# A change to a kernel

A Trainium2 kernel in raw Bass. Each change is traced through the code before it is run; then its result is given, and at the end why.

## The inputs

From the reference program:

~~~python
D_MODEL = 1024
BATCH = 1
SEQ = 256
DEPTH = 2
EPS = 1e-6
GRID_W = 64
D_MIX = D_MODEL
HEAD_DIM = 64
ATT_HEADS = (D_MIX // 2) // HEAD_DIM
ATT_KV_HEADS = 2
ATT_GROUP = ATT_HEADS // ATT_KV_HEADS
ATT_WIDTH = ATT_HEADS * HEAD_DIM
KV_WIDTH = ATT_KV_HEADS * HEAD_DIM
ATT_SCALE = HEAD_DIM ** -0.5
Q_BLOCK = 128
ROPE_THETA = 10000.0
ROPE_AXIS_DIM = HEAD_DIM // 2
HGRN_WIDTH = D_MIX // 4
HGRN_DK = 64
HGRN_DV = 64
HGRN_HEADS = HGRN_WIDTH // HGRN_DV
HGRN_CHUNK = 16
CONV_WIDTH = D_MIX - ATT_WIDTH - HGRN_WIDTH
CONV_KERNEL = 31
CONV_PAD = (CONV_KERNEL - 1) // 2
D_FF = 4 * D_MODEL
IN_COLS = ATT_WIDTH + 2 * KV_WIDTH + 5 * HGRN_WIDTH + 2 * CONV_WIDTH
N_A_LAYERS = DEPTH // 2
N_B_LAYERS = DEPTH - N_A_LAYERS
DN_ALPHA = (2.0 * DEPTH) ** 0.25
DN_BETA = (8.0 * DEPTH) ** -0.25
LN_EPS = 1e-5
HEAD_NORM_EPS = 1e-6
MIX_WIDTH = D_MODEL
MEM_LEN = 256
MEM_HEADS = 4
MEM_HEAD_DIM = D_MODEL // 16
MEM_WIDTH = MEM_HEADS * MEM_HEAD_DIM
GLA_HEADS = 4
GLA_GATE_RANK = 16
def setup_inputs(seed=0):
    out = dict(first_inputs(seed))
    for name, value in second_inputs(seed + 1).items():
        if name != "x":
            out[name + "_2"] = value
    return out
def setup_inputs(seed=0):
    import zlib
    import numpy as np
    out = dict(_drawn_inputs(seed))
    spreads = {}
    factors = {'q_norm': 5.952,
     'k_norm': 6.797,
     'conv_ln_b': 4.442,
     'a_b_gate_2': 8.0,
     'a_norm_g_2': 21.918}
    for name, (base, spread) in spreads.items():
        noise = np.random.default_rng([zlib.crc32(name.encode()), seed]).standard_normal(out[name].shape)
        drawn = base * np.exp(spread * noise) if base else spread * noise
        out[name] = jnp.asarray(drawn.astype(out[name].dtype))
    for name, factor in factors.items():
        out[name] = (out[name] * factor).astype(out[name].dtype)
    return out
~~~

## The kernel

This version passes the check below. Parts that the changes do not touch are left out, as marked.

~~~python
from contextlib import ExitStack
import numpy as np
import concourse.bass as bass
from concourse import mybir
F32 = mybir.dt.float32
BF16 = mybir.dt.bfloat16
F32R = mybir.dt.float32r
I32 = mybir.dt.int32
U32 = mybir.dt.uint32
ALU = mybir.AluOpType
ACT = mybir.ActivationFunctionType
AX = mybir.AxisListType
P = 128
TOK = 256
TT = TOK // P
D = 1024
KT = D // P
DEPTH = 2
HP = 2048
SLOTS = 4
HEAD = 64
EPS = 1e-6
LN_EPS = 1e-5
# ... lines 24 to 35 left out
DN_ALPHA = (2.0 * DEPTH) ** 0.25
NEG = -1.0e30
KEYS = 128
# ... lines 39 to 42 left out
PAIRS = KEYS // 2
AHEAD = 32
UNIT = 4
UNITS = TOK // UNIT
# ... lines 47 to 58 left out
N_IN, N_OUT, N_UP, N_DOWN = 10, 4, 16, 16
N_FIRST = [N_IN + N_OUT + 1 + N_UP + N_DOWN + (1 if l == 0 else 0) for l in range(DEPTH)]
N_MIX2, N_WQ, N_DENSE, N_SHARED = [11, 10], 8, 2 * PAIRS, 6
# ... lines 62 to 66 left out
HP_DENSE = [HP_SECOND[l] + N_MIX2[l] + N_OUT2[l] + N_WQ for l in range(DEPTH)]
# ... lines 68 to 92 left out
        self.eng, self.own, self.count = eng, own, {}
    def mark(self, ins, s=None, n=1):
        s = self.own if s is None else s
        self.count[s.name] = self.count.get(s.name, 0) + n
        ins.then_inc(s, n)
        return self.count[s.name]
    def step(self, ins, s=None):
        s = self.own if s is None else s
        self.eng.wait_ge(s, self.mark(ins, s))
def build(nc, stream, x_in, mem_in, const_in, par_in, lb_in, par2_in, wg2_in, mask_in, lev_in, rows_in, sk_in, out):
    ctx = ExitStack()
    with ctx:
        sems = {}
        def sem(name):
            if name not in sems:
                sems[name] = ctx.enter_context(nc.semaphore(name))
            return sems[name]
        cursor = [(nc.sbuf_base + 63) // 64 * 64]
        end = nc.sbuf_usable_end // 64 * 64
        def at(name, shape, dt=F32, off=None):
            size = int(np.prod(shape[1:])) * (2 if dt == BF16 else 4)
            o = cursor[0] if off is None else off
            if off is None:
                cursor[0] += (size + 63) // 64 * 64
            assert o + size <= end, (name, o + size, end)
            return nc.alloc_sbuf_tensor_at(name, list(shape), dt, offset=o)
        RAW = at("raw", [P, SLOTS, HP])
        HI = [at(f"hi{i}", [P, HP], F32R) for i in range(SLOTS)]
        LO = [at(f"lo{i}", [P, HP], F32R) for i in range(SLOTS)]
        XH = at("xh", [P, KT, TOK], F32R)
        XL = at("xl", [P, KT, TOK], F32R)
        cst0 = cursor[0]
        CST = at("cst", [P, N_CONST])
        SMALL = at("small", [P, 112])
        X = at("x", [P, TT, D])
        mix0 = cursor[0]
# ... lines 129 to 153 left out
        r1 = cursor[0]
        QK2 = at("qk2", [P, 5, TOK])
# ... lines 156 to 162 stand in the diff
        MEMH = at("memh", [P, KT, TOK], F32R, off=mix0 + 40960)
        MEML = at("meml", [P, KT, TOK], F32R, off=mix0 + 49152)
        KVM = [at(f"kvm{i}", [P, 512], off=mix0 + (57344 if i < 3 else 8192)) for i in range(N_MEM)]
        HH = at("hh", [P, 32, TOK], F32R, off=mix0)
# ... lines 167 to 173 stand in the diff
            return CST[:, a:b]
# ... lines 175 to 182 left out
        ROWS = at("rows", [P, 2, D])
# ... lines 184 to 258 left out
        AH = [at(f"ah{i}", [P, 512], F32R) for i in range(2)]
        AL = [at(f"al{i}", [P, 512], F32R) for i in range(2)]
# ... lines 261 to 268 left out
        PS = [ctx.enter_context(nc.psum_tensor(f"lin{i}", [P, 512], F32)) for i in range(4)]
        M = [ctx.enter_context(nc.psum_tensor(f"m{i}", [P, 512], F32)) for i in range(4)]
# ... lines 271 to 275 left out
        bank_free = [sem(f"bank_free{i}") for i in range(4)]
        hi_ready, lo_ready, hp_used = sem("hi_ready"), sem("lo_ready"), sem("hp_used")
# ... lines 278 to 285 left out
        def evicted(eng, i, it=0):
            eng.wait_ge(bank_free[i % 4], reads_before(i) + 1 + it)
        block = ctx.enter_context(nc.Block())
        @block.sync
        def _(sp):
            sp.dma_start(X[:], x_in.rearrange("(t p) d -> p t d", p=P)).then_inc(sem("x_loaded"), 16)
            for i in range(SLOTS):
                if i == 1:
                    sp.wait_ge(sem("x_loaded"), 16)
                sp.dma_start(RAW[:, i, :], stream[i]).then_inc(raw_loaded[i], 16)
            rounds = N_HP // SLOTS
            with sp.Fori(1, rounds) as g:
                for i in range(SLOTS):
                    sp.wait_ge(lo_ready, g * SLOTS + (i + 1 - SLOTS))
                    sp.dma_start(RAW[:, i, :], stream[g * SLOTS + i]).then_inc(raw_loaded[i], 16)
# ... lines 301 to 309 stand in the diff
                c = 16 + 8 * (n % 4)
                act.wait_ge(sem("nb_ready"), g + 1)
# ... lines 312 to 337 left out
        def attention_act(act, a, g0, heads, scale, dst, part, PM=PM, PT=PT, between=lambda n: None, panel=lambda n: None):
# ... lines 339 to 364 left out
        def _(act):
            a = Steps(act, sem("act_step"))
            nxt = [0]
            def hi(i, it=0):
                act.wait_ge(raw_loaded[i % SLOTS], 16 * (i // SLOTS + 1) + it * 16)
                if i >= SLOTS:
                    act.wait_ge(hp_used, i + 1 - SLOTS + it * SLOTS)
                act.activation(HI[i % SLOTS][:], RAW[:, i % SLOTS, :], ACT.Copy).then_inc(hi_ready, 1)
# ... lines 373 to 376 left out
            def xh_evict(inst, gain=None):
                for kp in range(4):
                    act.wait_ge(sem("t_done"), 4 * inst + kp + 1)
                    if gain is None:
                        ins = act.activation(flat(XH[:, 2 * kp:2 * kp + 2, :]), M[kp][:], ACT.Copy)
                    else:
                        act.activation(XH[:, 2 * kp, :], M[kp][:, 0:256], ACT.Copy, scale=gain(2 * kp))
                        ins = act.activation(XH[:, 2 * kp + 1, :], M[kp][:, 256:512], ACT.Copy, scale=gain(2 * kp + 1))
                    a.mark(ins, sem("xh_ready"))
            def rstd(out_, in_, n, eps, signal=None):
                a.step(act.activation(out_, in_, ACT.Ln, scale=1.0 / n, bias=eps))
                a.step(act.activation(out_, out_, ACT.Exp, scale=-0.5), signal)
# ... lines 389 to 398 stand in the diff
            act.preload_act_table_set("natural_log_exp_and_others")
            act.wait_ge(sem("lb_shifted"), 1)
            a.step(act.activation(LBS[:, 0:8], LBS[:, 0:8], ACT.Exp), sem("lb_exp"))
            def mem_evict(g):
                i = HP_MEM[g]
                act.wait_ge(hp_used, i + 1)
                act.activation(KVM[g][:], PS[i % 4][:], ACT.Copy).then_inc(bank_free[i % 4], 1)
                evicted(act, i)
                act.dma_start(mem_scr[g // 2][:, 512 * (g % 2):512 * (g % 2) + 512], KVM[g][:]).then_inc(sem("kvm_stored"), 16)
# ... lines 408 to 417 stand in the diff
                else:
                    hi_to(h0 + 3)
                    act.wait_ge(hp_used, h0)
# ... lines 421 to 425 left out
                def diags(n0, n1):
                    for n in range(n0, n1):
# ... lines 428 to 430 left out
                        a.mark(act.activation(DG[:, n % DIAGS, :], cst("ident"), ACT.Copy, scale=par(l, "cw", n)), sem("diag_ready"))
                def qk_rstd(j):
                    n = 512 if j < 2 else 256
                    act.wait_ge(sem("qss_done"), 3 * l + j + 1)
                    rstd(flat(QK3[:])[:, 512 * j:512 * j + n], M[2][:, 0:n], HEAD, EPS, sem("qrs_ready"))
                for u in range(N_IN):
                    hi_to(h0 + u + 4)
                    i = h0 + u
                    act.wait_ge(hp_used, i + 1)
# ... lines 440 to 470 left out
                rstd(TB[:], M[3][:], HEAD, EPS, sem("hrs_ready"))
# ... lines 472 to 474 left out
                def conv_silu(n):
                    if n == 4:
                        act.wait_ge(sem("cvar_done"), l + 1)
                        rstd(XX[:, 1, 0:256], PS[1][:, 256:512], 256, EPS, sem("crs_ready"))
# ... lines 479 to 482 left out
                    elif n == 6:
                        act.wait_ge(sem("mix_ready"), l + 1)
                        a.mark(act.activation(flat(XH[:, 4:8, :]), flat(MIXF[:, 4:8, :]), ACT.Copy), sem("mixh_ready"))
                eight_heads_act(act, a, l, more_diags, conv_silu)
                a.step(act.activation(flat(XH[:, 0:4, :]), flat(MIXF[:, 0:4, :]), ACT.Copy), sem("mixh_ready"))
                if l == 0:
                    for kp in range(4):
                        act.wait_ge(sem("mt_done"), kp + 1)
# ... lines 491 to 499 stand in the diff
                hi_to(h1 + 3)
                with act.Fori(0, N_UP // 4) as it:
                    for u in range(4):
                        hi(h1 + u + 3, it)
                        act.wait_ge(hp_used, h1 + u + 1 + it * 4)
                        act.wait_ge(sem("hid_ready"), 16 * l + u + 1 + it * 4)
                        act.activation(RB[:, u % 2, :], PS[(h1 + u) % 4][:], ACT.Relu).then_inc(bank_free[(h1 + u) % 4], 1)
                        evicted(act, h1 + u, it)
                        act.activation(flat(HH[:, bass.ds(it * 8 + 2 * u, 2), :]), RB[:, u % 2, :],
                                       ACT.Square).then_inc(sem("sq_ready"), 1)
                nxt[0] = h1 + N_UP + 3
# ... lines 511 to 517 stand in the diff
                    act.dma_start(dst_, src_).then_inc(sem(f"mix_loaded{l}"), 16)
                hi_to(HP_SHARED + 2 if l > 0 else s0 + 3)
                xh_evict(4 + 2 * l)
                if l > 0:
                    for u in range(N_SHARED):
                        hi_to(HP_SHARED + u + 4)
                        i = HP_SHARED + u
                        act.wait_ge(hp_used, i + 1)
# ... lines 526 to 530 left out
                        ins.then_inc(bank_free[i % 4], 1)
                def mixing_panel(u):
                    hi_to(s0 + u + 4)
                    i = s0 + u
                    act.wait_ge(hp_used, i + 1)
# ... lines 536 to 596 left out
                else:
# ... lines 598 to 604 left out
                    for n in range(2 * SLOT_H):
                        act.wait_ge(sem("dnb_ready"), n + 1)
                        c = 48 + 2 * (n % 2)
                        a.mark(act.activation(S3[:, n % 2, :], S3[:, n % 2, :], ACT.Exp, scale=KEYS ** -0.5, bias=SMALL[:, c:c + 1],
                                              accum_out=SMALL[:, c + 1:c + 2]), sem("dexp_ready"))
# ... lines 610 to 615 left out
                    act.wait_ge(sem("do_ready"), SLOT_H)
                    mix_high(SLOT_H - 1, SLOT_H)
# ... lines 618 to 629 stand in the diff
                xh_evict(5 + 2 * l)
                if l == 0:
                    mem_evict(3)
                for u in range(N_WQ):
                    hi_to(w0 + u + 4)
                    i = w0 + u
                    act.wait_ge(hp_used, i + 1)
                    act.activation(flat(QP[:, 2 * u:2 * u + 2, :]), PS[i % 4][:], ACT.Copy).then_inc(bank_free[i % 4], 1)
# ... lines 638 to 640 left out
                d0 = w0 + N_WQ
                t0, s00 = UNITS * l, PAIRS * l
                def gelu(s):
                    act.wait_ge(hp_used, d0 + u_at(s) + 1)
                    if s >= AHEAD:
                        act.wait_ge(sem("al_ready"), s00 + s - AHEAD + 1)
# ... lines 647 to 649 left out
                    act.activation(H[:, s % AHEAD, :], PS[s % 4][:], ACT.Gelu).then_inc(sem("ge_ready"), 1)
                def act_high(s):
                    act.wait_ge(sem("a_ready"), s00 + s + 1)
                    if s >= 2:
                        act.wait_ge(hp_used, d0 + v_at(s - 2) + 1)
# ... lines 655 to 688 left out
                for s in range(PAIRS):
# ... lines 690 to 694 left out
                    if s < PAIRS - AHEAD:
                        hi(i + 4)
                        gelu(AHEAD + s)
                    if s == PAIRS - 16:
                        act.wait_ge(sem("al_ready"), s00 + s)
                        act.dma_start(X[:], x_scr).then_inc(sem("x_back"), 16)
# ... lines 701 to 708 stand in the diff
                c = 16 + 8 * (n % 4)
                dve.wait_ge(sem("sc_done"), 8 * l + n + 1)
                v.step(dve.tensor_reduce(SMALL[:, c:c + 2], SB[n % 3][:].rearrange("p (q k) -> p q k", q=2), AX.X, ALU.max))
                v.step(dve.tensor_scalar(SMALL[:, c + 2:c + 4], SMALL[:, c:c + 2], -scale, None, ALU.mult), sem("nb_ready"))
# ... lines 713 to 726 left out
        def attention_dve(dve, v, g0, heads, scale, PM=PM, between=lambda n: None):
            def head_max(n):
# ... lines 729 to 732 left out
                v.step(dve.tensor_scalar(SMALL[:, c + 2:c + 4], SMALL[:, c:c + 2], -scale, None, ALU.mult), sem("nb_ready"))
# ... lines 734 to 748 left out
        def _(dve):
            v = Steps(dve, sem("dve_step"))
            nxt = [0]
            def lo(i, it=0):
                dve.wait_ge(hi_ready, i + 1 + it * 4)
                dve.tensor_tensor(LO[i % SLOTS][:], RAW[:, i % SLOTS, :], HI[i % SLOTS][:].bitcast(F32), ALU.subtract).then_inc(lo_ready, 1)
            def lo_to(n):
                while nxt[0] < min(n, N_HP):
                    lo(nxt[0])
                    nxt[0] += 1
            def xl_evict(inst, gain=None):
                for kp in range(4):
                    dve.wait_ge(sem("xh_ready"), 4 * inst + kp + 1)
                    hi_ = XH[:, 2 * kp:2 * kp + 2, :].bitcast(F32)
                    if gain is None:
                        ins = dve.tensor_tensor(flat(XL[:, 2 * kp:2 * kp + 2, :]), M[kp][:], flat(hi_), ALU.subtract)
                    else:
                        for j in range(2):
# ... lines 767 to 787 stand in the diff
            v.step(dve.tensor_tensor(LBS[:, 4:8], LBS[:, 4:8], LBS[:, 8:12], ALU.subtract), sem("lb_shifted"))
            dve.wait_ge(sem("lb_exp"), 1)
            v.step(dve.tensor_tensor(LBS[:, 8:12], LBS[:, 0:4], LBS[:, 4:8], ALU.add))
# ... lines 791 to 794 left out
            lb4 = [LB[:, l, :, :, 0].rearrange("p a b -> p a b") for l in range(DEPTH)]
            p4 = [LBS[:, 4 * l:4 * l + 4].rearrange("p (a b) -> p a b", b=2) for l in range(DEPTH)]
            for l in range(DEPTH):
                v.step(dve.tensor_tensor(lb4[l], p4[l], p4[0], ALU.subtract))
                v.step(dve.tensor_scalar(LB[:, l, :, :, 1], lb4[l], -1.0, 1.0, ALU.mult, ALU.add))
# ... lines 800 to 807 stand in the diff
                for d in range(2):
                    dve.wait_ge(sem("gates_ready"), 3 * l + d + 1)
                    parts = [(slice(256 * ht, 256 * ht + 256), LB[:, l, d, ht, 0:1], LB[:, l, d, ht, 1:2]) for ht in range(2)]
                    for c, lb, om in parts:
                        v.mark(dve.tensor_scalar(KS[:, d, c], E[:, d, c], -1.0, 1.0, ALU.mult, ALU.add))
                    for c, lb, om in parts:
                        v.mark(dve.tensor_scalar(F[:, d, c], E[:, d, c], om, lb, ALU.mult, ALU.add))
                    dve.wait_ge(sem("dve_step"), v.count["dve_step"])
# ... lines 816 to 821 left out
                v.mark(dve.tensor_tensor(ACC[:], KS[:, 0, :], KS[:, 1, :], ALU.add), sem("ksum_ready"))
                lo_to(h0 + 7)
                def step(st):
                    dve.wait_ge(sem("hsc_done"), 2 * (STEPS * l + st + 1))
                    if st == 1:
                        dve.wait_ge(sem("lev_loaded"), 16)
                    if st >= 2:
                        dve.wait_ge(sem("hval_done"), 2 * (STEPS * l + st - 1))
                    for j in range(2):
                        sc, ss = M[j][:], SS[:, st % 2, j, :]
                        if st == 0:
                            ins = dve.tensor_tensor(ss.rearrange("p (h i) -> p h i", i=P), sc.rearrange("p (h i) -> p h i", i=P),
                                                    cst("ident").unsqueeze(1).to_broadcast([P, 4, P]), ALU.mult)
                        elif st <= LEVELS:
                            ins = dve.tensor_tensor(ss.rearrange("p (d h i) -> p d h i", d=2, i=64), sc.rearrange("p (d h i) -> p d h i", d=2, i=64),
                                                    LEV[:, st - 1, :, :].unsqueeze(2).to_broadcast([P, 2, 4, 64]), ALU.mult)
                        else:
                            ins = dve.tensor_copy(ss, sc)
                        v.mark(ins, sem("hsm_ready"))
                    if not 1 <= st <= LEVELS:
                        return
                    n = st - 1
                    m, blocks = 1 << n, 2 * TOK >> st
                    for d in range(2):
                        tot = F[:, d, :] if n == 0 else TOT[(n - 1) % 2][:, d, 0:2 * TOK >> n]
                        tot = tot.rearrange("p (b s) -> p b s", s=2)
                        dve.wait_ge(sem("qs_ready"), 2 * ((LEVELS + 1) * l + n) + d + 1)
                        if st < LEVELS:
                            v.mark(dve.tensor_tensor(TOT[n % 2][:, d, 0:blocks], tot[:, :, 0], tot[:, :, 1], ALU.mult))
                        for t, side in ((KS, d), (QS, 1 - d)):
                            x = halves(t[:, d, :], m)[:, :, side, :]
                            ins = dve.tensor_tensor(x, x, tot[:, :, 1 - side].unsqueeze(2).to_broadcast([P, blocks, m]), ALU.mult)
                        v.mark(ins, sem("qs_ready"))
# ... lines 855 to 883 left out
                dve.wait_ge(sem("dve_step"), v.count["dve_step"])
# ... lines 885 to 927 left out
                if l == 0:
                    for kp in range(4):
# ... lines 930 to 938 stand in the diff
                    for u in range(4):
                        lo(h1 + u + 3, it)
                        dve.wait_ge(bank_free[(h1 + u) % 4], reads_before(h1 + u) + 1 + it)
                        dve.tensor_tensor(SQ[:], RB[:, u % 2, :], RB[:, u % 2, :], ALU.mult).then_inc(sem("hsq2"), 1)
                        dve.wait_ge(sem("hsq2"), 16 * l + u + 1 + it * 4)
                        dve.wait_ge(sem("sq_ready"), 16 * l + u + 1 + it * 4)
# ... lines 945 to 947 left out
                        dve.wait_ge(sem("hid_ready"), 16 * l + u + 3 + it * 4)
                        if u == 3:
                            dve.wait_ge(sem("kvm_stored"), 16 * (2 * l + 1))
# ... lines 951 to 971 stand in the diff
                v.step(ins)
# ... lines 973 to 979 left out
                for g in range(groups):
# ... lines 981 to 987 stand in the diff
                lo_to(HP_SHARED + 2 if l > 0 else s0 + 3)
                if l == 0:
                    lo_to(s0 + 7)
# ... lines 991 to 1000 left out
                    v.step(dve.tensor_tensor(KE[k96].rearrange("p h (n c) -> p (h n) c", c=GLA_C),
                                             bc[:, :, GLA_C - 1].unsqueeze(2).to_broadcast([GLA_K, 16, GLA_C]), bc, ALU.subtract), sem("cum_ready"))
# ... lines 1003 to 1041 left out
                else:
# ... lines 1043 to 1052 left out
                    def slot_sum(n):
# ... lines 1054 to 1061 left out
                        v.step(dve.tensor_scalar(o, S3[:, n % 2, 0:256], SMALL[:, 53:54], None, ALU.mult), sem("dsm_ready"))
# ... lines 1063 to 1079 left out
                    mix_low(6, 8, 2)
                    mix_low(SLOT_H - 1, SLOT_H, 3)
# ... lines 1082 to 1100 stand in the diff
                if l == 0:
                    v.step(dve.tensor_copy(IOT[:], cst("iota")[:, 0:TOPK].unsqueeze(2).to_broadcast([P, TOPK, TOPK])))
# ... lines 1103 to 1118 left out
                v.step(dve.tensor_tensor(GX[:], BS[:], BS[:, :, 0:1].to_broadcast([P, TT * PH, TOPK]), ALU.subtract), sem("gx_shifted"))
                dve.wait_ge(lo_ready, d0 + POOL_LO)
# ... lines 1121 to 1152 left out
                t0, s00 = UNITS * l, PAIRS * l
# ... lines 1154 to 1171 left out
                def act_low(s):
                    dve.wait_ge(sem("ah_ready"), s00 + s + 1)
                    dve.tensor_tensor(AL[s % 2][:], H[:, s % AHEAD, :], AH[s % 2][:].bitcast(F32), ALU.subtract).then_inc(sem("al_ready"), 1)
# ... lines 1175 to 1184 left out
                for s in range(PAIRS):
# ... lines 1186 to 1190 left out
                    if s + 1 < PAIRS:
                        act_low(s + 1)
                    if s < PAIRS - AHEAD:
# ... lines 1194 to 1213 stand in the diff
            pool.dma_start(LEV[:], lev_in).then_inc(sem("lev_loaded"), 16)
            pool.wait_ge(sem("hval_done"), 2 * STEPS)
# ... lines 1216 to 1222 left out
            for g in range(1, N_MEM):
                if g == 1:
                    pool.wait_ge(hp_used, HP_MEM[1] - 4)
# ... lines 1226 to 1231 left out
            for l in range(DEPTH):
                d0 = HP_DENSE[l]
                w0, s00 = d0 - N_WQ, PAIRS * l
                pool.wait_ge(lo_ready, w0 + 3)
                for i in range(w0 + 3, d0 + POOL_LO):
                    pool.wait_ge(hi_ready, i + 1)
                    pool.tensor_tensor(LO[i % SLOTS][:], RAW[:, i % SLOTS, :], HI[i % SLOTS][:].bitcast(F32), ALU.subtract).then_inc(lo_ready, 1)
                for i in range(2):
                    pool.wait_ge(sem(f"table_stored{i}"), 16 * (STORES // 2) * (l + 1))
                for c in range(GLOADS):
                    if c >= 2:
                        pool.wait_ge(sem("a_ready"), s00 + GSTEPS * (c - 1))
# ... lines 1244 to 1246 left out
        def _(pe):
            def warm(n, bank):
                for _ in range(n):
# ... lines 1250 to 1262 stand in the diff
                return pe.matmul(out_, al, bh, start=False, stop=last, **kw)
            def hp_wait(i, it=0, bank=True):
                pe.wait_ge(lo_ready, i + 1 + it * 4)
                if bank and reads_before(i) > 0:
                    pe.wait_ge(bank_free[i % 4], reads_before(i) + it)
            def half(i, modes, it=0, hh=XH, hl=XL, k0=0, first=True, last=True, between=lambda c: None, inst=None):
                hp_wait(i, it, first)
                def operand(start, k):
                    if inst is not None and start and k % 2 == 0:
                        pe.wait_ge(sem("xl_ready"), 4 * inst + k // 2 + 1)
                s, b = i % SLOTS, PS[i % 4]
                wh, wl = (t[s][:].rearrange("p (k n) -> p k n", k=KT) for t in (HI, LO))
# ... lines 1275 to 1294 left out
                ins.then_inc(hp_used, 1)
                between(1)
            def wide(i, i0, n, hh, hl, k0, first, last):
                pe.wait_ge(lo_ready, i + 1)
                wh, wl = (t[i % SLOTS][:].rearrange("p (k n) -> p k n", k=KT // 2) for t in (HI, LO))
                for tt in range(TT):
                    j = i0 + 2 * n + tt
                    if first and reads_before(j) > 0:
                        pe.wait_ge(bank_free[j % 4], reads_before(j))
                    for k in range(KT // 2):
# ... lines 1305 to 1310 stand in the diff
                    if n >= 2:
                        pe.wait_ge(sem("exp_ready"), g - 1)
# ... lines 1313 to 1338 left out
            def mem_panel(g):
                pe.wait_ge(*((sem("meml_ready"), 4) if g == 0 else (sem("memt_loaded"), 32 * g)))
                half(HP_MEM[g], "rr" if g % 2 else "cc", hh=MEMH, hl=MEML)
            for l in range(DEPTH):
# ... lines 1343 to 1349 stand in the diff
                    else:
# ... lines 1351 to 1457 left out
                for n in range(8):
# ... lines 1459 to 1476 left out
                    for kt in range(2):
# ... lines 1478 to 1484 stand in the diff
                            pe.wait_ge(sem("memr_loaded"), 16)
                            for kp in range(4):
                                for j in range(2):
                                    for tt in range(TT):
# ... lines 1489 to 1509 stand in the diff
                        half(HP_SHARED + u, "cc" if u < 3 else "rr", inst=6 if u == 0 else None)
                def mixing_panel(u):
                    half(s0 + u, "rr" if l == 0 and u >= 5 else "cc", inst=4 if l == 0 and u == 0 else None)
# ... lines 1513 to 1580 left out
                else:
# ... lines 1582 to 1610 left out
                        ins.then_inc(sem("dpv_done"), 1)
                    pe.wait_ge(sem("do_ready"), SLOT_H)
# ... lines 1613 to 1624 stand in the diff
                        pe.wait_ge(sem("keysc_ready"), PH * l + h - 3)
                    for tt in range(TT):
# ... lines 1627 to 1636 left out
                d0 = w0 + N_WQ
                t0, s00 = UNITS * l, PAIRS * l
# ... lines 1639 to 1647 left out
                def expert_in(i, b, ready, it=0, between=lambda q: None):
# ... lines 1649 to 1651 left out
                    wh, wl = (t[(d0 + i) % SLOTS][:].rearrange("p (k n) -> p k n", k=KT) for t in (HI, LO))
# ... lines 1653 to 1658 left out
                def expert_out(i, s, it=0, per=8):
                    pe.wait_ge(lo_ready, d0 + i + 1 + it * per)
                    pe.wait_ge(sem("al_ready"), s00 + s + 1 + it * 4)
                    vh, vl = (t[(d0 + i) % SLOTS][:].rearrange("p (b n) -> p b n", b=2) for t in (HI, LO))
                    for bi in range(2):
                        for tt in range(TT):
                            for n in range(2):
                                c = slice(512 * n, 512 * n + 512)
                                m = slice(256 * bi + P * tt, 256 * bi + P * tt + P)
                                ins = three(M[2 * tt + n][:], AH[s % 2][:, m], AL[s % 2][:, m], vh[:, bi, c], vl[:, bi, c], False, False, skip_group_check=True)
                    ins.then_inc(hp_used, 1)
# ... lines 1670 to 1684 left out
                for n in range(4):
                    for j in range(4):
                        pe.matmul(M[n][:, P * j:P * j + P], cst("zero"), cst("zero"), start=(j == 0), stop=False, skip_group_check=True)
                with pe.Fori(0, (PAIRS - AHEAD) // 4) as it:
# ... lines 1689 to 1700 stand in the diff
def _wide_panels(w, order):
    k = w.shape[0] // 512
# ... lines 1703 to 1731 left out
    at = np.concatenate([[0], np.cumsum(sizes)])
# ... lines 1733 to 1821 left out
~~~

## The check

Each version is built for the chip and then run in the instruction-level simulator with its race detector on. The run must end, and the outputs must be finite and agree with the reference within bounds. A version can fail by a data race, a semaphore race, a deadlock, NaN or inf, wrong values, a read of memory that it has not written, or a refusal by the build. The simulator fills memory that was never written with NaN and refuses most reads of bytes that still belong to an earlier tile. The race detector takes semaphore waits and drains, with what follows from them, as order. Queue order serves between TensorE's matmuls and transposes, except in the row-tile case below; on another engine it does not order a compute instruction's write after an earlier compute instruction's read, whatever the distance. It also counts as data races, when nothing orders them, two engines on one PSUM bank and 32-partition quadrant, reads included; two matmuls from different row tiles of one tiling mode into one bank and quadrant; and two Pool instructions in which different Q7 cores both read or both write the same 16 partitions, the cores being counted from each operand's start partition. A wait on an engine's compute instruction covers its earlier compute instructions. Most reads of SBUF or PSUM bytes last written under another tensor's name are refused, padding included.

## Change 1, to the kernel above

~~~diff
--- before.py
+++ after.py
@@ -156,7 +156,6 @@
         QK3 = at("qk3", [P, 5, TOK])
         LEV = at("lev", [P, LEVELS, 2, 64], off=top - 4 * LEVELS * 128)
         assert cursor[0] <= top - 4 * LEVELS * 128, (cursor[0], top)
-        XS = at("xs", [P, TT, D], off=r1)
         PM = at("pm", [P, 3, 2, TOK], off=r1)
         PT = at("pt", [P, 2, 2, TOK], off=r1 + 6144)
         MEMR = at("memr", [P, TT, D], off=mix0 + 8192)
@@ -167,7 +166,7 @@
         HL = at("hl", [P, 32, TOK], F32R, off=mix0 + 32768)
         RB = at("rb", [P, 2, 2 * TOK], off=mix0 + 65536)
         SQ = at("sq", [P, 2 * TOK], off=mix0 + 65536 + 4096)
-        XS2 = at("xs2", [P, TT, D], off=mix0 + 65536)
+        XS = at("xs", [P, TT, D], off=mix0 + 65536)
         assert mix0 + 65536 + 8192 <= top - 4 * LEVELS * 128
         def cst(name):
             a, b = CONST[name]
@@ -301,9 +300,10 @@
             for i in range(SLOTS * rounds, N_HP):
                 sp.wait_ge(lo_ready, i + 1 - SLOTS)
                 sp.dma_start(RAW[:, i % SLOTS, :], stream[i]).then_inc(raw_loaded[i % SLOTS], 16)
-            sp.wait_ge(sem("x_final"), 1)
-            sp.dma_start(out.rearrange("(t p) d -> p t d", p=P), X[:]).then_inc(sem("out_stored"), 16)
-            sp.wait_ge(sem("out_stored"), 16)
+            for tt in range(TT):
+                sp.wait_ge(sem("x_ready"), 2 * 2 * DEPTH + tt + 1)
+                sp.dma_start(out[P * tt:P * tt + P, :], X[:, tt, :]).then_inc(sem("out_stored"), 16)
+            sp.wait_ge(sem("out_stored"), 32)
         def eight_heads_act(act, a, l, extra, between):
             def exps(n):
                 g = 8 * l + n
@@ -389,10 +389,17 @@
             def sigmoid(t, signal):
                 a.step(act.activation(t, t, ACT.Ln, bias=1.0))
                 a.mark(act.activation(t, t, ACT.Exp, scale=-1.0), signal)
-            def rms_rows(junk):
+            def rms_rows(junk, h=None):
                 for tt in range(TT):
+                    if h is not None:
+                        for n in range(2):
+                            evicted(act, h + 2 * n + tt)
                     a.step(act.activation(junk[:, tt, :], X[:, tt, :], ACT.Square, accum_out=SMALL[:, tt:tt + 1]))
-                rstd(SMALL[:, 2:4], SMALL[:, 0:2], D, EPS, sem("row_rstd"))
+                    rstd(SMALL[:, 2 + tt:3 + tt], SMALL[:, tt:tt + 1], D, EPS, sem("row_rstd"))
+            def ln_rows(e):
+                for tt in range(TT):
+                    act.wait_ge(sem("ln_var"), 2 * (e - 1) + tt + 1)
+                    rstd(SMALL[:, 60 + tt:61 + tt], SMALL[:, 57 + 2 * tt:58 + 2 * tt], 1, LN_EPS, sem("ln_rstd"))
             act.dma_start(CST[:], const_in).then_inc(sem("cst_loaded"), 16)
             act.dma_start(LBS[:], lb_in).then_inc(sem("cst_loaded"), 16)
             act.dma_start(PR[:], par_in.rearrange("l p n -> p l n")).then_inc(sem("cst_loaded"), 16)
@@ -408,10 +415,7 @@
             act.wait_ge(sem("x_loaded"), 16)
             for l in range(DEPTH):
                 h0 = HP_FIRST[l]
-                if l > 0:
-                    for u in range(4):
-                        evicted(act, h0 - 5 + u)
-                rms_rows(XS)
+                rms_rows(XS, h0 - 5 if l > 0 else None)
                 if l == 0:
                     act.wait_ge(sem("cst_loaded"), 48)
                     hi_to(1)
@@ -491,9 +495,7 @@
                         a.mark(act.activation(flat(MEMH[:, 2 * kp:2 * kp + 2, :]), M[kp][:], ACT.Copy), sem("memh_ready"))
                 h1 = h0 + N_IN + N_OUT + 1
                 hi_to(h1 + 1)
-                for u in range(4):
-                    evicted(act, h1 - 5 + u)
-                rms_rows(XS2)
+                rms_rows(XS, h1 - 5)
                 hi_to(h1 + 2)
                 xh_evict(1 + 2 * l, lambda k: par(l, "norm_mlp", k))
                 mem_evict(2 * l)
@@ -511,7 +513,7 @@
                 hi_to(h1 + N_UP + N_DOWN + 2)
             for l in range(DEPTH):
                 s0 = HP_SECOND[l]
-                act.wait_ge(sem("x_ready"), 2 * l + 1)
+                act.wait_ge(sem("x_ready"), 4 * l + 2)
                 act.wait_ge(hp_used, HP_SHARED if l > 0 else s0)
                 for dst_, src_ in [(ROWS[:], rows_in[2 * l].partition_broadcast(P)), (KVL[:], mem_scr[l])] + \
                         ([(WG2[96:112, :], wg2_in), (P2[:], par2_in)] if l == 0 else [(DM[:], mask_in)]):
@@ -618,12 +620,11 @@
                     hi_to(s0 + N_MIX2[l] + 3)
                 w0 = s0 + N_MIX2[l] + N_OUT2[l]
                 hi_to(w0 + 3)
-                act.wait_ge(sem("ln_var"), 2 * l + 1)
-                rstd(SMALL[:, 60:62], SMALL[:, 56:60].rearrange("p (t k) -> p t k", k=2)[:, :, 1], 1, LN_EPS, sem("ln_rstd"))
+                ln_rows(2 * l + 1)
                 def head_scores(h):
                     act.wait_ge(sem("keysc_done"), PH * l + h + 1)
                     a.mark(act.activation(SC[:, :, 2 * h:2 * h + 2, :], M[h % 4][:].rearrange("p (t s k) -> p t s k", t=TT, s=2), ACT.Copy), sem("keysc_ready"))
-                act.wait_ge(sem("x_ready"), 2 * l + 2)
+                act.wait_ge(sem("x_ready"), 4 * l + 4)
                 act.dma_start(x_scr, X[:]).then_inc(sem("x_spilled"), 16)
                 act.dma_start(SK[:], sk_in[l]).then_inc(sem("keys_loaded"), 16)
                 hi_to(w0 + 3)
@@ -701,8 +702,7 @@
                         act.dma_start(ROWS[:], rows_in[2 * l + 1].partition_broadcast(P)).then_inc(sem("x_back"), 16)
                 nxt[0] = d0 + N_DENSE
                 hi_to(d0 + N_DENSE + 2)
-                act.wait_ge(sem("ln_var"), 2 * l + 2)
-                rstd(SMALL[:, 60:62], SMALL[:, 56:60].rearrange("p (t k) -> p t k", k=2)[:, :, 1], 1, LN_EPS, sem("ln_rstd"))
+                ln_rows(2 * l + 2)
         def eight_heads_dve(dve, v, l, between):
             scale = HEAD ** -0.5
             def head_max(n):
@@ -767,21 +767,25 @@
                             ins = dve.scalar_tensor_tensor(out=XL[:, 2 * kp + j, :], in0=M[kp][:, 256 * j:256 * j + 256],
                                                            scalar=gain(2 * kp + j), in1=hi_[:, j, :], op0=ALU.mult, op1=ALU.subtract)
                     v.mark(ins, sem("xl_ready"))
-            def norm_rows(dst, inst):
-                dve.wait_ge(sem("row_rstd"), inst)
+            def norm_rows(dst, q, tt):
+                dve.wait_ge(sem("row_rstd"), 2 * q + tt + 1)
+                v.mark(dve.tensor_scalar(dst[:, tt, :], X[:, tt, :], SMALL[:, 2 + tt:3 + tt], None, ALU.mult), sem("rows_ready"))
+            def sums_done(h, r, tt, n):
+                if tt == 0:
+                    dve.wait_ge(sem("first_rows"), r + 1)
+                else:
+                    dve.wait_ge(hp_used, h + 3 + n)
+            def residual(h, r, dst, q):
+                lo_to(h + 6)
                 for tt in range(TT):
-                    ins = dve.tensor_scalar(dst[:, tt, :], X[:, tt, :], SMALL[:, 2 + tt:3 + tt], None, ALU.mult)
-                v.mark(ins, sem("rows_ready"))
-            def residual(h):
-                for u in range(4):
-                    n, tt = divmod(u, 2)
-                    if u == 2:
-                        lo_to(h + 6)
-                    dve.wait_ge(hp_used, h + 3 + n)
-                    xv = X[:, tt, 512 * n:512 * n + 512]
-                    dve.tensor_tensor(xv, xv, PS[(h + u) % 4][:], ALU.add).then_inc(bank_free[(h + u) % 4], 1)
-                for u in range(4):
-                    evicted(dve, h + u)
+                    for n in range(2):
+                        sums_done(h, r, tt, n)
+                        i, xv = h + 2 * n + tt, X[:, tt, 512 * n:512 * n + 512]
+                        dve.tensor_tensor(xv, xv, PS[i % 4][:], ALU.add).then_inc(bank_free[i % 4], 1)
+                    for n in range(2):
+                        evicted(dve, h + 2 * n + tt)
+                    if dst is not None:
+                        norm_rows(dst, q, tt)
             dve.wait_ge(sem("cst_loaded"), 48)
             v.step(dve.tensor_tensor(LBS[:, 8:12], LBS[:, 0:4], LBS[:, 4:8], ALU.max))
             v.step(dve.tensor_tensor(LBS[:, 0:4], LBS[:, 0:4], LBS[:, 8:12], ALU.subtract))
@@ -800,8 +804,9 @@
             dve.memset(UP[:], 0.0).then_inc(sem("hid_ready"), 2)
             for l in range(DEPTH):
                 h0 = HP_FIRST[l]
-                norm_rows(XS, 2 * l + 1)
                 if l == 0:
+                    for tt in range(TT):
+                        norm_rows(XS, 0, tt)
                     lo_to(1)
                 xl_evict(2 * l, lambda k: par(l, "norm_mix", k))
                 lo_to(h0 + 6)
@@ -930,9 +935,8 @@
                         dve.wait_ge(sem("memh_ready"), kp + 1)
                         m = slice(2 * kp, 2 * kp + 2)
                         v.mark(dve.tensor_tensor(flat(MEML[:, m, :]), M[kp][:], flat(MEMH[:, m, :].bitcast(F32)), ALU.subtract), sem("meml_ready"))
-                residual(h0 + N_IN)
+                residual(h0 + N_IN, 2 * l, XS, 2 * l + 1)
                 h1 = h0 + N_IN + N_OUT + 1
-                norm_rows(XS2, 2 * l + 2)
                 xl_evict(1 + 2 * l, lambda k: par(l, "norm_mlp", k))
                 lo_to(h1 + 3)
                 with dve.Fori(0, N_UP // 4) as it:
@@ -951,21 +955,15 @@
                             dve.wait_ge(sem("memt_stored"), 32)
                 nxt[0] = h1 + N_UP + 3
                 lo_to(h1 + N_UP + N_DOWN + 2)
-                residual(h1 + N_UP + N_DOWN - 4)
+                residual(h1 + N_UP + N_DOWN - 4, 2 * l + 1, XS if l + 1 < DEPTH else None, 2 * l + 2)
             STATS = SMALL[:, 64:112].rearrange("p (t c k) -> p t c k", t=TT, k=6)
-            def layer_norm(n, chunks):
-                for tt in range(TT):
-                    ins = dve.bn_aggr(SMALL[:, 56 + 2 * tt:58 + 2 * tt], STATS[:, tt, 0:chunks, :])
-                v.step(ins, sem("ln_var"))
-                for tt in range(TT):
-                    ins = dve.scalar_tensor_tensor(out=X[:, tt, :], in0=X[:, tt, :], scalar=SMALL[:, 56 + 2 * tt:57 + 2 * tt], in1=ROWS[:, 0, :],
-                                                   op0=ALU.subtract, op1=ALU.mult)
-                v.step(ins)
-                dve.wait_ge(sem("ln_rstd"), n)
-                for tt in range(TT):
-                    ins = dve.scalar_tensor_tensor(out=X[:, tt, :], in0=X[:, tt, :], scalar=SMALL[:, 60 + tt:61 + tt], in1=ROWS[:, 1, :],
-                                                   op0=ALU.mult, op1=ALU.add)
-                v.step(ins, sem("x_ready"))
+            def layer_norm(e, tt):
+                v.step(dve.bn_aggr(SMALL[:, 56 + 2 * tt:58 + 2 * tt], STATS[:, tt, 0:2, :]), sem("ln_var"))
+                v.step(dve.scalar_tensor_tensor(out=X[:, tt, :], in0=X[:, tt, :], scalar=SMALL[:, 56 + 2 * tt:57 + 2 * tt], in1=ROWS[:, 0, :],
+                                                op0=ALU.subtract, op1=ALU.mult))
+                dve.wait_ge(sem("ln_rstd"), 2 * (e - 1) + tt + 1)
+                v.step(dve.scalar_tensor_tensor(out=X[:, tt, :], in0=X[:, tt, :], scalar=SMALL[:, 60 + tt:61 + tt], in1=ROWS[:, 1, :],
+                                                op0=ALU.mult, op1=ALU.add), sem("x_ready"))
             def best16(values, spare, top_, idx, groups):
                 for g in range(groups):
                     ins = dve.max(top_(g)[:, 0:8], values(g))
@@ -981,7 +979,7 @@
                     ins = dve.max_index(idx(g)[:, 8:16], top_(g)[:, 8:16], spare(g))
                 v.step(ins)
             k96 = slice(0, GLA_K)
-            v.mark(dve.memset(SMALL[:, 43:44], 0.0), sem("x_ready"))
+            v.mark(dve.memset(SMALL[:, 43:44], 0.0), sem("x_ready"), 2)
             for l in range(DEPTH):
                 s0 = HP_SECOND[l]
                 xl_evict(4 + 2 * l)
@@ -1082,19 +1080,18 @@
                 dve.wait_ge(sem("dve_step"), v.count["dve_step"])
                 v.step(dve.memset(SMALL[:, 46:47], 0.0), sem("mix2l_ready"))
                 w0 = s0 + N_MIX2[l] + N_OUT2[l]
-                lo_to(w0)
-                for u in range(4):
-                    i = s0 + N_MIX2[l] + u
-                    n, tt = divmod(u, 2)
-                    if u >= 2:
-                        lo_to(w0 + u - 1)
-                    dve.wait_ge(hp_used, s0 + N_MIX2[l] + 3 + n)
-                    xv = X[:, tt, 512 * n:512 * n + 512]
-                    dve.scalar_tensor_tensor(out=xv, in0=xv, scalar=DN_ALPHA, in1=PS[i % 4][:], op0=ALU.mult, op1=ALU.add).then_inc(bank_free[i % 4], 1)
-                    evicted(dve, i)
-                    ins = dve.bn_stats(STATS[:, tt, n, :], xv)
-                v.step(ins)
-                layer_norm(2 * l + 1, 2)
+                h = s0 + N_MIX2[l]
+                lo_to(h + 6)
+                for tt in range(TT):
+                    for n in range(2):
+                        sums_done(h, 2 * DEPTH + l, tt, n)
+                        i, xv = h + 2 * n + tt, X[:, tt, 512 * n:512 * n + 512]
+                        dve.scalar_tensor_tensor(out=xv, in0=xv, scalar=DN_ALPHA, in1=PS[i % 4][:], op0=ALU.mult, op1=ALU.add).then_inc(bank_free[i % 4], 1)
+                    for n in range(2):
+                        evicted(dve, h + 2 * n + tt)
+                        ins = dve.bn_stats(STATS[:, tt, n, :], X[:, tt, 512 * n:512 * n + 512])
+                    v.step(ins)
+                    layer_norm(2 * l + 1, tt)
                 xl_evict(5 + 2 * l)
                 lo_to(w0 + 3)
                 d0 = w0 + N_WQ
@@ -1194,20 +1191,18 @@
                         lo(i + 4)
                 nxt[0] = d0 + N_DENSE
                 lo_to(d0 + N_DENSE + 2)
-                dve.wait_ge(sem("f_done"), l + 1)
                 dve.wait_ge(sem("x_back"), 32 * (l + 1))
                 for tt in range(TT):
+                    dve.wait_ge(sem("f_done"), 2 * l + tt + 1)
                     for n in range(2):
                         xv = X[:, tt, 512 * n:512 * n + 512]
                         ins = dve.scalar_tensor_tensor(out=xv, in0=xv, scalar=DN_ALPHA, in1=M[2 * tt + n][:], op0=ALU.mult, op1=ALU.add)
-                        count = v.mark(ins)
-                for tt in range(TT):
+                        count = v.mark(ins, sem("f_read"))
                     for n in range(2):
-                        dve.wait_ge(sem("dve_step"), count - 3 + 2 * tt + n)
+                        dve.wait_ge(sem("f_read"), count - 1 + n)
                         ins = dve.bn_stats(STATS[:, tt, n, :], X[:, tt, 512 * n:512 * n + 512])
-                v.step(ins)
-                layer_norm(2 * l + 2, 2)
-            v.step(dve.memset(SMALL[:, 45:46], 0.0), sem("x_final"))
+                    v.step(ins)
+                    layer_norm(2 * l + 2, tt)
         @block.gpsimd
         def _(pool):
             pool.wait_ge(sem("x_loaded"), 16)
@@ -1250,13 +1245,14 @@
                     pe.matmul(bank[:, 0:256], cst("ident"), CST[:, 0:256], start=True, stop=True)
             def transposes(inst, src, ready, n=0, bank=M[0]):
                 warm(n, bank)
-                ready()
-                for kp in range(4):
-                    for j in range(2):
-                        for tt in range(TT):
+                for tt in range(TT):
+                    ready(tt)
+                    for kp in range(4):
+                        for j in range(2):
                             k = 2 * kp + j
                             ins = pe.transpose(M[kp][:, 256 * j + P * tt:256 * j + P * tt + P], src[:, tt, P * k:P * k + P], cst("ident"))
-                    ins.then_inc(sem("t_done"), 1)
+                        if tt == TT - 1:
+                            ins.then_inc(sem("t_done"), 1)
             def three(out_, ah, al, bh, bl, first, last, **kw):
                 pe.matmul(out_, ah, bh, start=first, stop=False, **kw)
                 pe.matmul(out_, ah, bl, start=False, stop=False, **kw)
@@ -1305,6 +1301,18 @@
                         ins = three(PS[j % 4][:], hh[:, k0 + k, P * tt:P * tt + P], hl[:, k0 + k, P * tt:P * tt + P], wh[:, k, :], wl[:, k, :],
                                     first and k == 0, last and k == KT // 2 - 1, skip_group_check=True)
                 ins.then_inc(hp_used, 1)
+            def wide_rows(i, i0, hh, hl, k0):
+                pe.wait_ge(lo_ready, i + 2)
+                for tt in range(TT):
+                    for n in range(2):
+                        wh, wl = (t[(i + n) % SLOTS][:].rearrange("p (k n) -> p k n", k=KT // 2) for t in (HI, LO))
+                        for k in range(KT // 2):
+                            ins = three(PS[(i0 + 2 * n + tt) % 4][:], hh[:, k0 + k, P * tt:P * tt + P], hl[:, k0 + k, P * tt:P * tt + P], wh[:, k, :], wl[:, k, :],
+                                        False, k == KT // 2 - 1, skip_group_check=True)
+                        if tt == 1:
+                            ins.then_inc(hp_used, 1)
+                    if tt == 0:
+                        ins.then_inc(sem("first_rows"), 1)
             def attention_pe(g0, heads, q, k, val, part, PM=PM, PT=PT, panel=lambda n: None):
                 def scores(n):
                     g = g0 + n
@@ -1343,7 +1351,7 @@
                 h0 = HP_FIRST[l]
                 if l > 0:
                     mem_panel(1)
-                transposes(2 * l, XS, lambda: pe.wait_ge(sem("rows_ready"), 2 * l + 1), 11 if l == 0 else 2)
+                transposes(2 * l, XS, lambda tt: pe.wait_ge(sem("rows_ready"), 4 * l + tt + 1), 11 if l == 0 else 2)
                 def products(st):
                     if st == 0:
                         pe.wait_ge(sem("ksum_ready"), l + 1)
@@ -1478,7 +1486,7 @@
                         ins = pe.matmul(OB2[n % 2][o:o + 64, 0:256], VA[:, kt, o:o + 64], PT[:, n % 2, kt, :], start=(kt == 0), stop=(kt == 1))
                     ins.then_inc(sem("pv_done"), 1)
                 pe.wait_ge(sem("mixl_ready"), 2 * l + 1)
-                for u in range(N_OUT):
+                for u in range(N_OUT - 1):
                     if u == 2:
                         pe.wait_ge(sem("mixl_ready"), 2 * l + 2)
                         if l == 0:
@@ -1489,21 +1497,34 @@
                                         k = 2 * kp + j
                                         ins = pe.transpose(M[kp][:, 256 * j + P * tt:256 * j + P * tt + P], MEMR[:, tt, P * k:P * k + P], cst("ident"))
                                 ins.then_inc(sem("mt_done"), 1)
-                    wide(h0 + N_IN + u, h0 + N_IN, u % 2, XH, XL, 4 - 4 * (u // 2), u < 2, u >= 2)
+                    if u < 2:
+                        wide(h0 + N_IN + u, h0 + N_IN, u, XH, XL, 4, True, False)
+                    else:
+                        wide_rows(h0 + N_IN + 2, h0 + N_IN, XH, XL, 0)
                 h1 = h0 + N_IN + N_OUT + 1
                 mem_panel(2 * l)
-                transposes(1 + 2 * l, XS2, lambda: pe.wait_ge(sem("rows_ready"), 2 * l + 2), 2)
+                transposes(1 + 2 * l, XS, lambda tt: pe.wait_ge(sem("rows_ready"), 4 * l + tt + 3), 2)
                 with pe.Fori(0, N_UP // 4) as it:
                     for u in range(4):
                         half(h1 + u, "cc", it, inst=2 * l + 1 if u == 0 else None)
                 h2 = h1 + N_UP
-                for u in range(N_DOWN):
+                for u in range(N_DOWN - 1):
                     pe.wait_ge(sem("hid_ready"), 16 * l + 2 * (u // 2) + 4)
-                    wide(h2 + u, h2, u % 2, HH, HL, 4 * (u // 2), u < 2, u >= N_DOWN - 2)
+                    if u < N_DOWN - 2:
+                        wide(h2 + u, h2, u % 2, HH, HL, 4 * (u // 2), u < 2, False)
+                    else:
+                        wide_rows(h2 + u, h2, HH, HL, 4 * (u // 2))
             k96 = slice(0, GLA_K)
             for l in range(DEPTH):
                 s0 = HP_SECOND[l]
-                transposes(4 + 2 * l, X, lambda: pe.wait_ge(sem("x_ready"), 2 * l + 1), 22 if l > 0 else 0, PS[3])
+                def rows_ready(tt):
+                    if l == 0:
+                        for n in range(2):
+                            evicted(pe, s0 - 4 + 2 * n + tt)
+                    else:
+                        pe.wait_ge(sem("f_read"), 4 * l)
+                        pe.wait_ge(sem("x_ready"), 4 * l + tt + 1)
+                transposes(4 + 2 * l, X, rows_ready, 16 if l > 0 else 0, PS[3])
                 warm(5, PS[3])
                 if l > 0:
                     for u in range(N_SHARED):
@@ -1613,12 +1634,13 @@
                     pe.wait_ge(sem("dsc_read"), 2 * SLOT_H)
                 warm(7, M[3])
                 pe.wait_ge(sem("mix2l_ready"), l + 1)
-                for u in range(N_OUT):
-                    wide(s0 + N_MIX2[l] + u, s0 + N_MIX2[l], u % 2, XH, XL, 4 * (u // 2), u < 2, u >= 2)
+                for u in range(2):
+                    wide(s0 + N_MIX2[l] + u, s0 + N_MIX2[l], u, XH, XL, 0, True, False)
+                wide_rows(s0 + N_MIX2[l] + 2, s0 + N_MIX2[l], XH, XL, 4)
                 w0 = s0 + N_MIX2[l] + N_OUT2[l]
                 if l == 0:
                     mem_panel(3)
-                transposes(5 + 2 * l, X, lambda: pe.wait_ge(sem("x_ready"), 2 * l + 2), 22 if l > 0 else 12)
+                transposes(5 + 2 * l, X, lambda tt: pe.wait_ge(sem("x_ready"), 4 * l + tt + 3), 16 if l > 0 else 1)
                 def head_scores(h):
                     evicted(pe, w0 + h)
                     if h >= 4:
@@ -1689,12 +1711,26 @@
                     for j in range(4):
                         expert_out(AHEAD + 2 * j, j, it)
                         expert_in(AHEAD + 2 * j + 1, PS[j], s00 + AHEAD + j - 3, it)
-                with pe.Fori(0, AHEAD // 4) as it:
+                with pe.Fori(0, AHEAD // 4 - 1) as it:
                     for j in range(4):
                         expert_out(2 * PAIRS - AHEAD + j, PAIRS - AHEAD + j, it, 4)
-                for n in range(4):
-                    ins = pe.matmul(M[n][:, 0:P], cst("zero"), cst("zero"), start=False, stop=True, skip_group_check=True)
-                ins.then_inc(sem("f_done"), 1)
+                for j in range(4, 2, -1):
+                    expert_out(2 * PAIRS - j, PAIRS - j)
+                pe.wait_ge(lo_ready, d0 + 2 * PAIRS)
+                pe.wait_ge(sem("al_ready"), s00 + PAIRS)
+                for tt in range(TT):
+                    for i in (2 * PAIRS - 2, 2 * PAIRS - 1):
+                        vh, vl = (t[(d0 + i) % SLOTS][:].rearrange("p (b n) -> p b n", b=2) for t in (HI, LO))
+                        for bi in range(2):
+                            for n in range(2):
+                                c = slice(512 * n, 512 * n + 512)
+                                m = slice(256 * bi + P * tt, 256 * bi + P * tt + P)
+                                ins = three(M[2 * tt + n][:], AH[i % 2][:, m], AL[i % 2][:, m], vh[:, bi, c], vl[:, bi, c], False, False, skip_group_check=True)
+                        if tt == 1:
+                            ins.then_inc(hp_used, 1)
+                    for n in range(2):
+                        ins = pe.matmul(M[2 * tt + n][:, 0:P], cst("zero"), cst("zero"), start=False, stop=True, skip_group_check=True)
+                    ins.then_inc(sem("f_done"), 1)
 def _half_panels(w):
     n = w.shape[1]
     return w.reshape(KT, P, n // 256, 256).transpose(2, 1, 0, 3).reshape(n // 256, P, HP)
~~~

### Trace

1. Hunks in order.
- `XS` leaves `r1` for `mix0 + 65536`, and the name `XS2` goes.
- SP stores the output per `tt` on `x_ready`; `out_stored` is waited at 32, and `x_final` goes.
- `rms_rows` works per row tile, with `evicted` waits inside; `ln_rows` is new.
- ACT's waits on `x_ready` become `4*l+2` and `4*l+4`.
- DVE: `norm_rows`, `residual`, `sums_done` and `layer_norm` go per `tt`; the initial `x_ready` mark adds 2; the tail uses `f_done` and `f_read`.
- PE: `transposes` has `tt` outermost; `wide_rows` merges the last two panels and signals `first_rows`; `rows_ready` is new; the last two dense panels are unrolled, and `f_done` comes twice per layer.

2. `x_ready` values. The memset adds 2, and each `layer_norm(e, tt)` adds 1. So e=1 reaches 3 and 4, e=2 reaches 5 and 6, e=3 reaches 7 and 8, e=4 reaches 9 and 10. ACT waits 2 and 6, then 4 and 8. PE waits `4*l+tt+1` at l=1, which is 5 and 6, and `4*l+tt+3`, which is 3, 4, 7, 8. SP waits `2*2*DEPTH+tt+1`, which is 9 and 10. All of these agree, and only DVE increments.

3. Other counters. `rows_ready` rises by one per `norm_rows(q, tt)`, giving q=0: 1, 2; q=1: 3, 4; q=2: 5, 6; q=3: 7, 8. PE waits 1, 2, 3, 4, then 5, 6, 7, 8. `row_rstd` is waited at `2*q+tt+1` and signalled once per `rstd`, so it agrees. `ln_var` and `ln_rstd` both use `2*(e-1)+tt+1`. `first_rows` is incremented in the order out l0, down l0, out l1, down l1, mix l0, mix l1. DVE's `r+1` is 1, 2, 3, 4, 5, 6.

4. `wide_rows` arithmetic. The old calls for u=2, 3 had `n=u%2`, bank `i0+2n+tt`, and weights from slot `i`. The new one takes slot `(i+n)%SLOTS` and the same bank. k0 was `4 - 4*(u//2)`, which is 0 at u=2; the new call passes 0. For the mix panels, 4 is passed and was 4. For the down panels u=14 gives k0=28, the same as for u=15. Start flags stay on the first two panels, since `False` is passed. `hid_ready` at u=14 waits 16l+18, as u=15 would have.

5. Is a weight slot released too early? `hp_used` rises at `tt == 1`, first after n=0, when slot i has served both row tiles, then after n=1. TensorE completes matmuls in program order, so the release is sound. DVE's second half waits `h + 3 + n`, which matches those two increments.

6. PSUM collision between DVE and PE. After `first_rows`, DVE reads banks h and h+2 while PE writes h+1 and h+3. The Trainium skill's PSUM page makes collision a matter of bank and quadrant; these banks differ. PE's next writer of bank h is the memory panel h+4, and `half` waits `bank_free` through `hp_wait`. Closed.

7. Deadlock in `residual`, where DVE now waits for ACT between the halves. DVE first runs `lo_to(h + 6)`. Panel h+5 needs `hi(h+5)`, which waits `hp_used` h+2, met after the two plain `wide` calls. PE's `wide_rows` waits `lo_ready` h+4, which is inside that range. ACT reaches `rms_rows(XS, h1 - 5)` after `hi_to(h1 + 1)`, whose last panel is h1=h+5, with the same need. ACT's earlier wait on `mt_done` is served at u=2, before `wide_rows`. For the down panels, `hi_to(h1 + N_UP + N_DOWN + 2)` ends at h+5 too. No cycle.

8. The same question for `layer_norm`. ACT runs `hi_to(w0 + 3)` before `ln_rows`. If `w0` is h+5 at l=0 (`N_OUT2` is left out; panel h+4 would be the memory one), the last panel is h+7, needing `hp_used` h+4. That is PE's final increment in `wide_rows`, which depends on no DVE read. At l=1 the need is smaller. The Pool engine takes over at `w0+3`, and `lo_to(h + 6)` stops below that, so no panel is split twice. Closed.

9. M banks under early transposes. `transposes` now starts after row tile 0. For inst 1, `rows_ready` follows DVE's own reads of M and its waits on `memh_ready`. For inst 5, `x_ready` 4l+3 comes after `ln_rstd`, so earlier ACT work is covered as well. For inst 6, DVE still has to read M[2] and M[3] after norm 0; `pe.wait_ge(sem("f_read"), 4 * l)` waits for all four. That line is essential, and its count is right: two marks per `tt`, four per layer. For inst 4, `evicted(pe, s0 - 4 + 2 * n + tt)` waits on the instructions that wrote X, so X is final. The warm products keep their places, only their numbers change.

10. Dense tail. `Fori(0, AHEAD // 4 - 1)` is 7 trips of 4: s from P'-32 to P'-5, with P'=64. Then j=4, 3 give s=60 and 61. The unrolled part covers panels 126 and 127. `AH[i % 2]` gives 0 for s=62 and 1 for s=63, as `s % 2` did. Both must be present together: `act_high(63)` waits for panel `v_at(61)`, taken as 125, which j=3 completes. The split of panel 127 needs `hp_used` d0+124, met by the loop. `hi_to(d0 + N_DENSE + 2)` ends at panel d0+129, needing d0+126, which is exactly reached after j=3. So ACT and DVE pass it before `f_done`. Parts of the ACT and DVE loop are left out.

11. `f_done` and `f_read`. PE finishes M[0], M[1] and signals 2l+1, then M[2], M[3]. DVE reads the first pair while PE writes the other pair, so the banks differ. `count` after two marks is 2 at tt=0, l=0; the waits are 1 and 2, then 3 and 4. `bn_stats` thus follows each write of X. The closing `v.step(ins)` covers both statistics before `bn_aggr`.

12. The move of `XS`. For the down phase it must lie clear of HH and HL: HL ends at `mix0 + 65536`, so it does. It shares bytes with RB and SQ. ACT's junk write waits `evicted` on DVE's adds, and DVE's earlier reads of RB and SQ precede those; ACT's own RB reads are covered through DVE's wait on `sq_ready`. Junk, rows and transposes all use the name XS, so no renamed bytes are read. Space: the old `XS2` had the same extent and the assert stands.

13. Does anything early in layer 0 live in those bytes? UP is cleared before the layers. Were it under XS, RB or HH, the first feed-forward would already spoil it for layer 1, unless it is cleared again in left-out lines. LBS and the mixing buffers are placed in left-out lines; mixing evictions wait `hp_used`, which follows the transposes. LBS cannot be settled from the print.

14. Output DMAs. Both raise `out_stored`, and the only wait is for the full 32, so no partial count is trusted. Each store reads its own X half after its last write.

15. Weighing. All traced counts, banks and slots agree, and no wait cycle appears. The riskiest new access is PE's early transpose into M at inst 6, closed by `pe.wait_ge(sem("f_read"), 4 * l)`. The remaining doubt is the unseen layout under the moved XS. The forecast is a pass.

Verdict before the run: it passes the check (chance of passing: 83 in 100).

### Result

The version passed the check. It also gave the right result on a Trainium2 chip.

## Why change 1 passed

A near version read memory that it had not written, or went out of bounds:

~~~text
RuntimeError: Attempt to read data for sbuf tensor hl_102 (id: 59) accessed memory that's potentially conflicting with
  - xs_91 (line 118, 
~~~

From that version to this one:

~~~diff
--- before.py
+++ after.py
@@ -157,5 +157,4 @@
         LEV = at("lev", [P, LEVELS, 2, 64], off=top - 4 * LEVELS * 128)
         assert cursor[0] <= top - 4 * LEVELS * 128, (cursor[0], top)
-        XS = at("xs", [P, TT, D], off=r1)
         PM = at("pm", [P, 3, 2, TOK], off=r1)
         PT = at("pt", [P, 2, 2, TOK], off=r1 + 6144)
@@ -168,5 +167,5 @@
         RB = at("rb", [P, 2, 2 * TOK], off=mix0 + 65536)
         SQ = at("sq", [P, 2 * TOK], off=mix0 + 65536 + 4096)
-        XS2 = at("xs2", [P, TT, D], off=mix0 + 65536)
+        XS = at("xs", [P, TT, D], off=mix0 + 65536)
         assert mix0 + 65536 + 8192 <= top - 4 * LEVELS * 128
         def cst(name):
@@ -497,5 +496,5 @@
                 h1 = h0 + N_IN + N_OUT + 1
                 hi_to(h1 + 1)
-                rms_rows(XS2, h1 - 5)
+                rms_rows(XS, h1 - 5)
                 hi_to(h1 + 2)
                 xh_evict(1 + 2 * l, lambda k: par(l, "norm_mlp", k))
@@ -937,5 +936,5 @@
                         m = slice(2 * kp, 2 * kp + 2)
                         v.mark(dve.tensor_tensor(flat(MEML[:, m, :]), M[kp][:], flat(MEMH[:, m, :].bitcast(F32)), ALU.subtract), sem("meml_ready"))
-                residual(h0 + N_IN, 2 * l, XS2, 2 * l + 1)
+                residual(h0 + N_IN, 2 * l, XS, 2 * l + 1)
                 h1 = h0 + N_IN + N_OUT + 1
                 xl_evict(1 + 2 * l, lambda k: par(l, "norm_mlp", k))
@@ -1505,5 +1504,5 @@
                 h1 = h0 + N_IN + N_OUT + 1
                 mem_panel(2 * l)
-                transposes(1 + 2 * l, XS2, lambda tt: pe.wait_ge(sem("rows_ready"), 4 * l + tt + 3), 2)
+                transposes(1 + 2 * l, XS, lambda tt: pe.wait_ge(sem("rows_ready"), 4 * l + tt + 3), 2)
                 with pe.Fori(0, N_UP // 4) as it:
                     for u in range(4):
~~~

The delicate place is the hand-over from the down panels of layer 0 to the norm of layer 1. `residual` now calls `norm_rows(dst, q, tt)` inside the row loop, and `rms_rows` squares row tile 0 into `junk` once that tile's banks are evicted. So ACT and DVE write XS after `first_rows`, while `wide_rows` still reads HH and HL for row tile 1.

That is sound for these reads if XS shares no byte with HH or HL. HL starts at `mix0 + 32768` and holds 32 × 256 × 4 = 32768 bytes, so it ends at `mix0 + 65536`, exactly where `XS = at("xs", [P, TT, D], off=mix0 + 65536)` begins.

The near version kept `off=r1`. Its message names a read of `hl_102` conflicting with `xs_91`, so r1's region overlaps HL; the value of r1 is left out. The likely pair is PE's HL read for row tile 1 against the ACT or DVE write of XS. The rule comes from the check: most reads of bytes last written under another name are refused.

Before the change r1 was safe there: `norm_rows` followed a `residual` that waited `hp_used` through `h + 3 + n` with n = 1, and ACT waited for four evictions. At the new place XS overlies RB and SQ, whose reads precede the evictions ACT waits for.

The trace in hindsight. Step 12 decided it: "HL ends at `mix0 + 65536`, so it does". It did not say that the row split is what makes the overlap live, and step 15 ranked the `f_read` wait as riskier; no run shows that wait removed.

Step 6 is too broad: "PE's next writer of bank h is the memory panel h+4". That fits both output projections, the first down call and the first mix call; after the second down call and the second mix call no `mem_panel` is issued. The other counts recompute.

Steps 8 (`N_OUT2`), 10 (`v_at(61)` as 125) and 13 (UP, LBS) rested on left-out lines or a guess. The pass settles for the check that the layout under XS is sound; the right result on trn2 agrees.

To carry over. When a whole-tensor step is split so that its first half's consumer starts while the producer still reads its operands, check in bytes that the consumer's scratch overlies none of those operands, even where it was safe before the split.
